# A change to a kernel

A Trainium2 kernel in raw Bass. Each change is traced through the code before it is run; then its result is given, and at the end why.

## The inputs

From the reference program:

~~~python
D_MODEL = 1024
BATCH = 1
SEQ = 512
DEPTH = 2
N_MEM = 256
N_MIXERS = 2
N_GLA = (DEPTH + 1) // 2
N_CONV = DEPTH // 2
GLA_HEADS = 4
GLA_DK = 128
GLA_DV = 256
GLA_QK = GLA_HEADS * GLA_DK
GLA_V = GLA_HEADS * GLA_DV
GLA_GATE_RANK = 16
GLA_GATE_NORM = 16.0
GLA_CHUNK = 64
CONV_CH = D_MODEL
CONV_WIDTH = 31
MEM_HEADS = 4
MEM_DH = 128
MEM_W = MEM_HEADS * MEM_DH
D_FF = 2816
ALPHA = (2 * DEPTH) ** 0.25
BETA = (8 * DEPTH) ** -0.25
LN_EPS = 1e-5
RMS_EPS = 1e-6
GLA_IN = 2 * GLA_QK + 2 * GLA_V + GLA_GATE_RANK + MEM_W
GLA_OUT_IN = GLA_V + MEM_W
CONV_IN = 2 * CONV_CH + MEM_W
CONV_OUT_IN = CONV_CH + MEM_W
kernel_name = "hybrid_gla_conformer_deepnorm_memory"
_drawn_inputs = setup_inputs
def setup_inputs(seed: int = 0) -> dict:
    key = jax.random.key(seed)
    ks = jax.random.split(key, 20)
    nrm = lambda k, shape, s: jax.random.normal(k, shape, jnp.float32) * s
    return {
        "x": nrm(ks[0], (BATCH, SEQ, D_MODEL), 1.0),
        "mem": nrm(ks[1], (BATCH, N_MEM, D_MODEL), 1.0),
        "ln_g": 1.0 + nrm(ks[2], (DEPTH, 3, D_MODEL), 0.01),
        "ln_b": nrm(ks[3], (DEPTH, 3, D_MODEL), 0.01),
        "ffn1_w_gu": nrm(ks[4], (DEPTH, D_MODEL, 2 * D_FF), D_MODEL ** -0.5),
        "ffn1_w_down": nrm(ks[5], (DEPTH, D_FF, D_MODEL), BETA * D_FF ** -0.5),
        "ffn2_w_gu": nrm(ks[6], (DEPTH, D_MODEL, 2 * D_FF), D_MODEL ** -0.5),
        "ffn2_w_down": nrm(ks[7], (DEPTH, D_FF, D_MODEL), BETA * D_FF ** -0.5),
        "mem_w_kv": nrm(ks[8], (DEPTH, D_MODEL, 2 * MEM_W), D_MODEL ** -0.5),
        "gla_w_in": nrm(ks[9], (N_GLA, D_MODEL, GLA_IN), D_MODEL ** -0.5),
        "gla_w_gate2": nrm(ks[10], (N_GLA, GLA_GATE_RANK, GLA_QK), GLA_GATE_RANK ** -0.5),
        "gla_b_gate": nrm(ks[11], (N_GLA, GLA_QK), 0.01),
        "gla_g_onorm": 1.0 + nrm(ks[12], (N_GLA, GLA_DV), 0.01),
        "gla_w_out": nrm(ks[13], (N_GLA, GLA_OUT_IN, D_MODEL), BETA * GLA_OUT_IN ** -0.5),
        "conv_w_in": nrm(ks[14], (N_CONV, D_MODEL, CONV_IN), D_MODEL ** -0.5),
        "conv_w_dw": nrm(ks[15], (N_CONV, CONV_WIDTH, CONV_CH), CONV_WIDTH ** -0.5),
        "conv_b_dw": nrm(ks[16], (N_CONV, CONV_CH), 0.01),
        "conv_ln_g": 1.0 + nrm(ks[17], (N_CONV, CONV_CH), 0.01),
        "conv_ln_b": nrm(ks[18], (N_CONV, CONV_CH), 0.01),
        "conv_w_out": nrm(ks[19], (N_CONV, CONV_OUT_IN, D_MODEL), BETA * CONV_OUT_IN ** -0.5),
    }
def setup_inputs(seed=0):
    import zlib
    import numpy as np
    out = dict(_drawn_inputs(seed))
    spreads = {}
    factors = {'gla_w_gate2': 3.108,
     'gla_b_gate': 24.252,
     'gla_g_onorm': 55.629,
     'conv_b_dw': 8.0,
     'conv_ln_g': 53.668,
     'conv_ln_b': 54.165,
     'mem': 3.328,
     'mem_w_kv': 3.24}
    for name, (base, spread) in spreads.items():
        noise = np.random.default_rng([zlib.crc32(name.encode()), seed]).standard_normal(out[name].shape)
        drawn = base * np.exp(spread * noise) if base else spread * noise
        out[name] = __import__('jax').numpy.asarray(drawn.astype(out[name].dtype))
    for name, factor in factors.items():
        out[name] = (out[name] * factor).astype(out[name].dtype)
    return out
~~~

## The kernel

This version passes the check below. Parts that the changes do not touch are left out, as marked.

~~~python
from contextlib import ExitStack
import concourse.bass as bass
from concourse import mybir
ALU = mybir.AluOpType
ACT = mybir.ActivationFunctionType
F32 = mybir.dt.float32
F32R = mybir.dt.float32r
I32 = mybir.dt.int32
AX_X = mybir.AxisListType.X
P = 128
SEQ = 512
D = 1024
DK = D // P
TB = SEQ // P
NMEM = 256
MB = NMEM // P
FF = 2816
FK = FF // P
HEADS = 4
# ... lines 20 to 25 left out
DEPTH = 2
ALPHA = (2 * DEPTH) ** 0.25
# ... lines 28 to 33 left out
ROW_G, ROW_B = 0, DEPTH * 3 * DK
# ... lines 35 to 37 left out
ROW_ONORM = ROW_GATE + HEADS
# ... lines 39 to 42 left out
GLA_N, GLA_OUT_N = 46, 62
CONV_N, CONV_OUT_N = 146, 160
# ... lines 45 to 47 left out
A_K, B_K = 4, 8
# ... lines 49 to 56 left out
def build(nc, a, out):
    kv_dram = nc.dram_tensor("kv_scratch", (DEPTH, P, 2048), F32, kind="Internal").ap()
    with ExitStack() as ctx:
# ... lines 60 to 73 left out
        whi = sb("whi", [P, 2, 8, 256], F32R)
# ... lines 75 to 87 left out
        ident = sb("ident", [P, P])
# ... lines 89 to 91 left out
        exp_last = sb("exp_last", [P, HEADS, NCH])
        xin, mem_in, mem_hi, mem_lo, kv_t, kv_v, rows_in, dw_in = views(
            ("xin", [P, TB, D], F32), ("mem_in", [P, MB, D], F32),
            ("mem_hi", [P, DK, NMEM], F32R), ("mem_lo", [P, DK, NMEM], F32R),
            ("kv_t", [P, DEPTH, 8, NMEM], F32), ("kv_v", [P, DEPTH, MB, 512], F32),
            ("rows_in", [ROWS, P], F32), ("dw_in", [WIDTH, D], F32))
        h_hi, h_lo = views(("h_hi", [P, FK, SEQ], F32R), ("h_lo", [P, FK, SEQ], F32R))
        qkv, mo_hi_g, mo_lo_g, qm_g, bk, ke, v_tok = views(
            ("qkv", [P, 16, SEQ], F32), ("mo_hi_g", [P, HEADS, SEQ], F32R), ("mo_lo_g", [P, HEADS, SEQ], F32R),
            ("qm_g", [P, HEADS, SEQ], F32), ("bk", [P, HEADS, SEQ], F32), ("ke", [P, HEADS, SEQ], F32),
            ("v_tok", [P, TB, D], F32))
        _, states, att0 = views(
            ("q_k", [P, 8, SEQ], F32), ("states", [P, 2, 7, 256], F32), ("att0", [P, TB, P], F32))
        _, r_act, _, y_lo, y_hi = views(
            ("q_k2", [P, 8, SEQ], F32), ("r_act", [P, 8, SEQ], F32), ("mo_qm", [P, 12, SEQ], F32),
            ("y_lo", [P, 8, SEQ], F32R), ("y_hi", [P, 8, SEQ], F32R))
        conv_in, qm_c, mo_hi_c, mo_lo_c, kv_c, pp_c, c_lo, cin_hi, cin_lo = views(
            ("conv_in", [P, DK, PAD + SEQ], F32), ("qm_c", [P, HEADS, SEQ], F32),
            ("mo_hi_c", [P, HEADS, SEQ], F32R), ("mo_lo_c", [P, HEADS, SEQ], F32R),
            ("kv_c", [P, 2048], F32), ("pp_c", [P, 2048], F32), ("c_lo", [P, DK, SEQ], F32R),
            ("cin_hi", [P, 2, PAD + SEQ], F32R), ("cin_lo", [P, 2, PAD + SEQ], F32R))
# ... lines 113 to 118 stand in the diff
        w_gate2 = act_out[0][0:RANK, :]
        uflat = u[:, :, :].rearrange("p k s -> p (k s)")
        kv_of = [uflat[:, 0:2048], kv_c[:, :]]
        pp_of = [uflat[:, 2048:4096], pp_c[:, :]]
        qm_of = [qm_g, qm_c]
        mo_hi_of, mo_lo_of = [mo_hi_g, mo_hi_c], [mo_lo_g, mo_lo_c]
        bank = [ctx.enter_context(nc.psum_tensor(f"bank{i}", [P, SEQ], F32)) for i in range(8)]
        rows_loaded, mem_loaded, x_loaded, consts, gate_w_loaded = (
            sem(n) for n in ("rows_loaded", "mem_loaded", "x_loaded", "consts", "gate_w_loaded"))
        raw_loaded = [sem("raw_loaded0"), sem("raw_loaded1")]
        hi_ready, lo_ready, w_used = sem("hi_ready"), sem("lo_ready"), sem("w_used")
        tr_done, tr_evac = sem("tr_done"), sem("tr_evac")
        mem_hi_ready, mem_ready = sem("mem_hi_ready"), sem("mem_ready")
        kv_evac, kvv_done, kvv_evac, kv_stored, kv_loaded = (
            sem(n) for n in ("kv_evac", "kvv_done", "kvv_evac", "kv_stored", "kv_loaded"))
# ... lines 134 to 140 left out
        centred, normed, affine_done, x_hi_ready, x_ready = (
            sem(n) for n in ("centred", "normed", "affine_done", "x_hi_ready", "x_ready"))
        gla_evac, z_mm, gate_act, gate_chain, vt_mm, v_evac, exps, prods = (
            sem(n) for n in ("gla_evac", "z_mm", "gate_act", "gate_chain", "vt_mm", "v_evac",
# ... lines 145 to 161 left out
        def _(sp):
            def load(n, s, src, free=None):
                if not isinstance(n, int) or n >= 2:
                    sp.wait_ge(lo_ready, n - 1 if free is None else free)
# ... lines 166 to 168 left out
            def ffn(f):
                layer, which = divmod(f, 2)
                w_gu = a["ffn1_w_gu" if which == 0 else "ffn2_w_gu"][layer].rearrange("(k p) n -> p k n", p=P)
                w_dn = a["ffn1_w_down" if which == 0 else "ffn2_w_down"][layer].rearrange("(k p) n -> p k n", p=P)
                n0 = FFN_N[f]
                with sp.Fori(0, FK // 2) as i:
                    load(n0 + 2 * i, 0, cols(w_gu, i * 256))
                    load(n0 + 2 * i + 1, 1, cols(w_gu, i * 256 + FF))
                n0 += FK
                with sp.Fori(0, 4) as p:
                    k = 0
                    for c, kc in enumerate(DOWN_K):
                        load(n0 + 4 * p + c, c % 2, cols(w_dn[:, k:k + kc, :], p * 256))
                        k += kc
            def out_proj(w, n0, free=None):
                w = w.rearrange("(k p) n -> p k n", p=P)
                wa, wb = w[:, B_K:B_K + A_K, :], w[:, 0:B_K, :]
# ... lines 186 to 193 left out
            def load_parameters():
                r0 = 0
                for name, rows in (("ln_g", DEPTH * 3 * DK), ("ln_b", DEPTH * 3 * DK), ("conv_b_dw", DK),
                                   ("conv_ln_g", DK), ("conv_ln_b", DK), ("gla_b_gate", HEADS), ("gla_g_onorm", 2)):
# ... lines 198 to 204 left out
            for layer in range(DEPTH):
                w = a["mem_w_kv"][layer].rearrange("(k p) n -> p k n", p=P)
                for c in range(4):
                    n = KV_N + 4 * layer + c
# ... lines 209 to 212 left out
            ffn(0)
            w = a["gla_w_in"][0].rearrange("(k p) n -> p k n", p=P)
            n = GLA_N
# ... lines 216 to 225 left out
            out_proj(a["gla_w_out"][0], GLA_OUT_N)
            ffn(1)
            ffn(2)
# ... lines 229 to 241 left out
            out_proj(a["conv_w_out"][0], CONV_OUT_N, free=DIAG_N)
            ffn(3)
# ... lines 244 to 250 left out
        def _(pool):
            def split_lo(n, s, kc=8, width=256, after_dve=False):
                pool.wait_ge(hi_ready, n + 1)
                if after_dve:
                    pool.wait_ge(lo_ready, n)
                nc.gpsimd.tensor_tensor(wlo[:, s, 0:kc, 0:width], raw[:, s, 0:kc, 0:width],
                                        whi[:, s, 0:kc, 0:width].bitcast(F32), ALU.subtract).then_inc(lo_ready, 1)
# ... lines 258 to 266 left out
            def rsqrt(ln):
                pool.wait_ge(var_ready, ln + 1)
                nc.gpsimd.tensor_tensor(rs, var, minus_half[:, 0:TB], ALU.pow).then_inc(rs_ready, 1)
            def ffn(f):
                n0 = FFN_N[f]
                split_lo(n0 + 2, 0, after_dve=True)
                split_lo(n0 + 3, 1)
                with pool.Fori(1, FK // 2 - 1) as i:
                    split_lo(n0 + 2 * i + 2, 0)
                    split_lo(n0 + 2 * i + 3, 1)
                down(n0 + FK)
            def down(n0):
                split_lo(n0, 0, 6)
                split_lo(n0 + 1, 1, 6)
                with pool.Fori(0, 3) as p:
                    for c in range(4):
                        split_lo(n0 + 4 * p + 2 + c, c % 2, DOWN_K[(c + 2) % 4])
                split_lo(n0 + 14, 0, 6)
                split_lo(n0 + 15, 1, 4)
            nc.gpsimd.memset(ones[:, :], 1.0).then_inc(consts, 1)
            nc.gpsimd.memset(ident[:, :], 0.0).then_inc(consts, 1)
            pool.wait_ge(consts, 2)
            nc.gpsimd.affine_select(out=ident[:, :], in_=ident[:, :], compare_op=ALU.not_equal, fill=1.0,
                                    base=0, pattern=[[-1, P]], channel_multiplier=1).then_inc(consts, 1)
            nc.gpsimd.memset(minus_half, -0.5).then_inc(consts, 1)
            for k in range(DK):
                pool.wait_ge(mem_hi_ready, 2 * k + 2)
                nc.gpsimd.tensor_tensor(mem_lo[:, k, :], kv_t[:, 0, k, :],
# ... lines 295 to 299 left out
            ffn(0)
            split_lo(GLA_N, 0, 8, P)
# ... lines 302 to 304 left out
            m = att_mask.rearrange("p (b i) -> p b i", b=TB)
            nc.gpsimd.affine_select(out=m, in_=m, compare_op=ALU.is_ge, fill=0.0, base=0,
                                    pattern=[[0, TB], [1, P]], channel_multiplier=-1).then_inc(gla_masks, 1)
            pool.wait_ge(gla_masks, 2)
            nc.gpsimd.memset(m[0:CHUNK, :, CHUNK:P], 0.0).then_inc(gla_masks, 1)
            split_lo(GLA_N + 2, 0, after_dve=True)
            split_lo(GLA_N + 3, 1, 8, P)
            with pool.Fori(0, 5) as i:
                split_lo(GLA_N + 4 + 2 * i, 0)
                split_lo(GLA_N + 5 + 2 * i, 1)
            split_lo(GLA_N + 14, 0)
            pool.wait_ge(rms_var, 1)
# ... lines 317 to 324 stand in the diff
            split_lo(FFN_N[2], 0)
            lo_of_x(LN_FFN[1], xlo, xhi)
            ffn(2)
            split_lo(CONV_N, 0)
            lo_of_x(LN_FFN[2], xlo, xhi)
            nc.gpsimd.memset(conv_in[:, :, 0:PAD], 0.0).then_inc(conv_pad, 1)
            def glu(i, c_evac):
                pool.wait_ge(conv_evac, c_evac)
                for t in range(2):
# ... lines 334 to 336 left out
            split_lo(n0 + 2, 0, after_dve=True)
            split_lo(n0 + 3, 1)
            glu(0, 4)
            split_lo(n0 + 4, 0)
            split_lo(n0 + 5, 1)
            glu(1, 8)
            split_lo(n0 + 6, 0)
            split_lo(n0 + 7, 1)
            split_lo(n0 + 8, 0)
            split_lo(n0 + 9, 1)
# ... lines 347 to 351 left out
            def diag_lo(g):
# ... lines 353 to 355 left out
                for t in range(2):
                    last = nc.gpsimd.tensor_tensor(
                        wlo[:, g % 2, 0:kc, t * P:(t + 1) * P],
                        ident[:, :].rearrange("p (a c) -> p a c", a=1).to_broadcast([P, kc, P]),
                        taps[:, :, t:t + 1].to_broadcast([P, kc, P]), ALU.mult)
                last.then_inc(lo_ready, 1)
            diag_lo(0)
            glu(2, 20)
            diag_lo(1)
            diag_lo(2)
            diag_lo(3)
            for c in range(3):
                split_lo(CONV_OUT_N + c, c % 2, (A_K, A_K, B_K)[c])
# ... lines 369 to 376 stand in the diff
            rsqrt(LN_FFN[3])
        @block.scalar
        def _(act):
            def split_hi(turn, s, kc=8, width=256, late=False):
                n = 2 * turn + s
                if isinstance(n, int) and n >= N_CHUNKS:
                    return
                if not isinstance(n, int) or n >= 2:
                    act.wait_ge(w_used, n - 1)
# ... lines 386 to 389 left out
                nc.scalar.copy(whi[:, s, 0:kc, 0:width], raw[:, s, 0:kc, 0:width]).then_inc(hi_ready, 1)
            def ffn_pair(f, i, nxt):
                t0 = FFN_N[f] // 2
                act.wait_ge(w_used, FFN_N[f] + 2 * i + 1)
                split_hi(t0 + i + 1, 0, 8 if nxt else DOWN_K[0], late=f == 3)
                for t in range(2):
                    if not isinstance(i, int) or f + i > 0:
                        act.wait_ge(h_done, FK * f + 2 * i)
                    nc.scalar.activation(act_out[t], bank[t][:, :], ACT.Silu).then_inc(silu_done, 1)
                act.wait_ge(w_used, FFN_N[f] + 2 * i + 2)
                split_hi(t0 + i + 1, 1, 8 if nxt else DOWN_K[1], late=f == 3)
                if isinstance(i, int) and f + i == 0:
                    act.wait_ge(kv_stored, 64)
                for t in range(2):
                    act.wait_ge(mul_done, FK * f + 2 * i + t + 1)
                    nc.scalar.copy(h_hi[:, bass.ds(2 * i + t, 1), :], act_out[t].rearrange("p (a s) -> p a s", a=1)).then_inc(h_hi_done, 1)
# ... lines 406 to 428 left out
            def out_proj(ln, n0):
                for q in range(2):
                    t0 = n0 // 2 + 2 * q
                    if q:
                        split_hi(t0 + 1, 0, B_K)
                    if ln == LN_GLA_OUT or q:
                        split_hi(t0 + 1, 1, B_K)
# ... lines 436 to 438 left out
                    split_hi(t0 + 2, 0, A_K if q == 0 else 8)
                    squares(ln, 2 * q + 1)
                    split_hi(t0 + 2, 1, A_K if q == 0 else 8)
# ... lines 442 to 464 left out
            def ffn(f):
                ffn_pair(f, 0, True)
                with act.Fori(1, FK // 2 - 1) as i:
                    ffn_pair(f, i, True)
                ffn_pair(f, FK // 2 - 1, False)
                down_pair(f, 0)
                with act.Fori(1, 3) as p:
                    down_pair(f, p)
                down_pair(f, 3, last=True)
                if f < 3:
                    norm(LN_FFN[f])
            def exps_of(m, h):
                g = HEADS * m + h
                probs = pp_of[m][:, 0:1024].rearrange("p (b m) -> p b m", b=TB)
# ... lines 479 to 481 left out
                for b in range(TB):
# ... lines 483 to 485 left out
            def probs_back(m, h):
                g = HEADS * m + h
                probs_t = pp_of[m][:, 1024:2048].rearrange("p (b s) -> p b s", b=MB)
# ... lines 489 to 492 left out
            def mo_hi_copy(m, h):
                g = HEADS * m + h
                act.wait_ge(mo_mm, g + 1)
                nc.scalar.copy(mo_hi_of[m][:, h, :], bank[7][:, :]).then_inc(mo_hi_done, 1)
            def x_part(k0):
                for k in range(k0, k0 + 4):
                    act.wait_ge(tr_done, 1 + DK + k)
                    nc.scalar.copy(u[:, k, :], bank[4 + k % 4][:, :]).then_inc(tr_evac, 1)
                    act.wait_ge(tr_evac, 1 + k)
                    nc.scalar.copy(xhi[:, k, :], u[:, k, :]).then_inc(x_hi_ready, 1)
            for k in range(DK):
                act.wait_ge(tr_done, 1 + k)
                nc.scalar.copy(kv_t[:, 0, k, :], bank[4 + k % 4][:, 0:NMEM]).then_inc(mem_hi_ready, 1)
                act.wait_ge(mem_hi_ready, 2 * k + 1)
                nc.scalar.copy(mem_hi[:, k, :], kv_t[:, 0, k, :]).then_inc(mem_hi_ready, 1)
                if k % 4 == 3:
                    split_hi(0, k // 4)
            for n in range(8):
                act.wait_ge(w_used, n + 1)
                split_hi(n // 2 + 1, n % 2)
                for t in range(2):
                    if n == 0 and t == 0:
                        act.wait_ge(mem_ready, DK)
                    nc.scalar.copy(kv_t[:, n // 4, 2 * (n % 4) + t, :], bank[2 * (n % 2) + t][:, 0:NMEM]).then_inc(kv_evac, 1)
                if n < 2:
                    x_part(4 * n)
                if n == 2:
                    act.wait_ge(tr_done, 2 * DK + 1)
                    nc.scalar.copy(prm[:, :], bank[4][:, 0:ROWS]).then_inc(tr_evac, 1)
                    act.wait_ge(tr_done, 2 * DK + 2)
                    nc.scalar.copy(w_dw[:, :], bank[5][:, 0:DK * WIDTH]).then_inc(tr_evac, 1)
                    act.wait_ge(tr_evac, DK + 2)
                    nc.scalar.copy(w_tap_hi[:, :], w_dw[:, PE_C * WIDTH:DK * WIDTH]).then_inc(tap_split, 1)
            for j in range(4):
                act.wait_ge(kvv_done, j + 1)
                nc.scalar.copy(kv_v[:, j // 2, j % 2, :], bank[4 + j][:, :]).then_inc(kvv_evac, 1)
            act.wait_ge(kvv_evac, 4)
            for layer in range(DEPTH):
                act.dma_start(kv_dram[layer, :, 0:1024],
                              kv_t[:, layer, 0:4, :].rearrange("p h m -> p (h m)")).then_inc(kv_stored, 16)
                act.dma_start(kv_dram[layer, :, 1024:2048],
                              kv_v[:, layer, :, :].rearrange("p b e -> p (b e)")).then_inc(kv_stored, 16)
            ffn(0)
            t0, n0 = GLA_N // 2, GLA_N
            act.dma_start(w_gate2, a["gla_w_gate2"][0]).then_inc(gate_w_loaded, 16)
            def step(j, kc=8, width=256):
                act.wait_ge(w_used, GLA_N + j + 1)
                split_hi(t0 + (j + 2) // 2, j % 2, kc, width)
# ... lines 541 to 549 left out
            def decays(h):
# ... lines 551 to 553 left out
                act.wait_ge(gate_chain, 3 * HEADS + 1)
# ... lines 555 to 560 left out
            def to_sbuf(dst, b):
                nc.scalar.copy(dst, bank[b][:, :]).then_inc(gla_evac, 1)
            step(0)
            nc.scalar.copy(a_t, bank[0][0:RANK, :]).then_inc(gla_evac, 1)
            step(1, 8, P)
            to_sbuf(qm_g[:, 0, :], 2)
            gate(0)
            step(2)
            to_sbuf(qm_g[:, 1, :], 0)
            to_sbuf(qm_g[:, 2, :], 1)
            gate(1)
            step(3)
            to_sbuf(qm_g[:, 3, :], 2)
# ... lines 574 to 582 stand in the diff
                        gate(3)
                elif j:
                    mo_hi_copy(0, j // 2 - 1)
# ... lines 586 to 596 stand in the diff
            kd_evac(0)
            for h in range(HEADS):
                if h + 1 < HEADS:
                    kd_evac(h + 1)
                for e, tmp in ((0, exp_a), (1, exp_b)):
                    b = bank[2 * (h % 2) + e][:, :]
                    act.wait_ge(o_mm, 2 * h + e + 1)
                    nc.scalar.copy(u[:, 2 * h + e, :], b).then_inc(o_read, 1)
                    if h:
                        act.wait_ge(ss_done, h)
                    nc.scalar.activation(tmp, b, ACT.Square).then_inc(o_read, 1)
            for j in range(4):
                step(12 + j, 8 if j < 2 else A_K)
                for t in range(2):
                    nc.scalar.activation(r_act[:, 2 * j + t, :], bank[2 * (j % 2) + t][:, :], ACT.Silu).then_inc(gla_evac, 1)
                for k in (range(0, 4) if j == 2 else range(4, 8) if j == 3 else ()):
                    if k == 6:
                        split_hi(GLA_OUT_N // 2 + 1, 0, B_K)
                    act.wait_ge(y_ready, k + 1)
                    nc.scalar.copy(y_hi[:, k, :], u[:, k, :]).then_inc(y_hi_done, 1)
            out_proj(LN_GLA_OUT, GLA_OUT_N)
            ffn(1)
            ffn(2)
            t0 = CONV_N // 2
            def conv_step(j, kc=8):
                act.wait_ge(w_used, CONV_N + j + 1)
                split_hi(t0 + (j + 2) // 2, j % 2, kc)
            def diag_hi(g):
                act.wait_ge(w_used, DIAG_N + g - 1)
                for j in range(TAPS_K[g]):
                    for t in range(2):
                        w = w_tap_hi[:, t * WIDTH + 8 * g + j:t * WIDTH + 8 * g + j + 1].bitcast(F32)
                        last = nc.scalar.activation(whi[:, g % 2, j, t * P:(t + 1) * P], ident[:, :], ACT.Copy, scale=w)
# ... lines 630 to 654 left out
            mo_hi_copy(1, 0)
# ... lines 656 to 662 left out
            act.wait_ge(w_used, DIAG_N)
            sigmoids(3)
            diag_hi(1)
            mo_hi_copy(1, 1)
# ... lines 667 to 672 left out
            mo_hi_copy(1, 2)
            exps_of(1, 3)
            split_hi(CONV_OUT_N // 2, 0, A_K)
            probs_back(1, 3)
            split_hi(CONV_OUT_N // 2, 1, A_K)
# ... lines 678 to 681 left out
            mo_hi_copy(1, 3)
            squares(LN_CONV, 2)
            split_hi(CONV_OUT_N // 2 + 1, 0, B_K)
            squares(LN_CONV, 3)
            split_hi(CONV_OUT_N // 2 + 1, 1, B_K)
            affine(LN_CONV, c_hi, ROW_CG, ROW_CB, ACT.Silu)
            out_proj(LN_CONV_OUT, CONV_OUT_N)
            ffn(3)
            ln = LN_FFN[3]
            for k in range(DK + 1):
# ... lines 692 to 696 left out
                if k:
# ... lines 698 to 701 left out
                    nc.scalar.copy(out_tok[:, j % 4, :, :],
                                   bank[j % 4][:, :].rearrange("p (b e) -> p b e", b=TB)).then_inc(fin_evac, 1)
        @block.vector
        def _(dve):
            def split_lo(n, s, kc=8, width=256):
                dve.wait_ge(hi_ready, n + 1)
                if n:
                    dve.wait_ge(lo_ready, n)
                nc.vector.tensor_tensor(wlo[:, s, 0:kc, 0:width], raw[:, s, 0:kc, 0:width],
                                        whi[:, s, 0:kc, 0:width].bitcast(F32), ALU.subtract).then_inc(lo_ready, 1)
            def ffn_pair(f, i):
                for t in range(2):
                    dve.wait_ge(w_used, FFN_N[f] + 2 * i + 2)
                    dve.wait_ge(silu_done, FK * f + 2 * i + t + 1)
                    nc.vector.tensor_tensor(act_out[t], act_out[t], bank[2 + t][:, :], ALU.mult).then_inc(mul_done, 1)
                for t in range(2):
                    dve.wait_ge(h_hi_done, FK * f + 2 * i + t + 1)
                    nc.vector.tensor_tensor(h_lo[:, bass.ds(2 * i + t, 1), :], act_out[t].rearrange("p (a s) -> p a s", a=1),
                                            h_hi[:, bass.ds(2 * i + t, 1), :].bitcast(F32),
                                            ALU.subtract).then_inc(h_done, 1)
# ... lines 722 to 742 left out
            def residual_pair(ln, p, n_used, coef, b0=0, last=False):
                for t in range(2):
# ... lines 745 to 762 left out
                    else:
                        dve.wait_ge(w_used, n_used)
# ... lines 765 to 768 left out
                    elif not (last and t == 1):
                        add_sum(ln, d)
                if not last:
                    add_square(ln, 2 * p + 1, 1)
            def residual_ffn(ln, n0):
                residual_pair(ln, 0, n0 + 4, 0.5)
                with dve.Fori(1, 3) as p:
                    residual_pair(ln, p, n0 + 4 * p + 4, 0.5)
                residual_pair(ln, 3, n0 + 16, 0.5, last=True)
# ... lines 778 to 783 stand in the diff
                for b in range(TB):
                    last = diagonal(to, values, b)
                last.then_inc(done, 1)
            def norm(ln):
                dve.wait_ge(stats_mm, ln + 1)
                nc.vector.tensor_scalar(mean_sq, bank[5][:, 0:8], 1.0 / D, None, ALU.mult).then_inc(stat_step, 1)
                dve.wait_ge(stat_step, 3 * ln + 1)
                nc.vector.tensor_tensor(sq_mean, mean_sq[:, 0:TB], mean_sq[:, 0:TB], ALU.mult).then_inc(stat_step, 1)
                diagonal(diag_mean, mean_sq, 0)
                dve.wait_ge(stat_step, 3 * ln + 2)
                nc.vector.tensor_tensor(var, mean_sq[:, TB:2 * TB], sq_mean, ALU.subtract).then_inc(stat_step, 1)
# ... lines 795 to 814 left out
            def ffn(f):
                ffn_pair(f, 0)
                with dve.Fori(1, FK // 2) as i:
                    ffn_pair(f, i)
                residual_ffn(LN_FFN[f], FFN_N[f] + FK)
                norm(LN_FFN[f])
            def maxima(m, h):
                g = HEADS * m + h
# ... lines 823 to 829 left out
            def normalise(m, h):
                g = HEADS * m + h
                probs = pp_of[m][:, 0:1024].rearrange("p (b m) -> p b m", b=TB)
# ... lines 833 to 835 left out
                for b in range(TB):
                    nc.vector.tensor_scalar(probs[:, b, :], probs[:, b, :], inv_sum[:, b:b + 1], None,
                                            ALU.mult).then_inc(p_norm, 1)
            def probs_back(m, h):
                g = HEADS * m + h
                probs_t = pp_of[m][:, 1024:2048].rearrange("p (b s) -> p b s", b=MB)
# ... lines 842 to 845 left out
            def mo_lo_part(m, h):
                dve.wait_ge(mo_hi_done, HEADS * m + h + 1)
                nc.vector.tensor_tensor(mo_lo_of[m][:, h, :], bank[7][:, :], mo_hi_of[m][:, h, :].bitcast(F32),
                                        ALU.subtract).then_inc(mo_done, 1)
            for n in range(10):
                split_lo(n, n % 2)
            ffn(0)
            split_lo(GLA_N + 1, 1, 8, P)
# ... lines 854 to 865 left out
            def decayed(h):
                dve.wait_ge(gate_chain, 3 * HEADS + 1)
                if h == 0:
                    dve.wait_ge(gla_evac, 5 + 8)
# ... lines 870 to 876 left out
                nc.vector.scalar_tensor_tensor(out=qkv[:, h, :], in0=qkv[:, h, :], scalar=GLA_SCALE, in1=exp_a,
                                               op0=ALU.mult, op1=ALU.mult).then_inc(prods, 1)
                dve.wait_ge(exps, 4 * h + 2)
                nc.vector.tensor_tensor(ke[:, h, :], qkv[:, 4 + h, :], exp_b, ALU.mult).then_inc(prods, 1)
                dve.wait_ge(exps, 4 * h + 4)
                nc.vector.tensor_tensor(qkv[:, 4 + h, :], qkv[:, 4 + h, :], exp_a, ALU.mult).then_inc(prods, 1)
# ... lines 883 to 885 left out
            for h in range(HEADS):
# ... lines 887 to 905 left out
            def mask_att(h):
# ... lines 907 to 909 left out
                nc.vector.copy_predicated(att[h % 2], att_mask.rearrange("p (b i) -> p b i", b=TB).bitcast(I32),
                                          bank[5][:, :].rearrange("p (b i) -> p b i", b=TB)).then_inc(att_evac, 1)
            mask_att(0)
            for h in range(HEADS):
# ... lines 914 to 926 left out
                if h + 1 < HEADS:
# ... lines 928 to 933 left out
            for h in range(HEADS):
                diagonals(ke[:, h, :], rms_r[:, TB * h:TB * h + TB], rms_diag)
            for h in range(HEADS):
                dve.wait_ge(rms_bcast, h + 1)
                for k in (2 * h, 2 * h + 1):
                    g = ROW_ONORM + k % 2
                    nc.vector.scalar_tensor_tensor(out=u[:, k, :], in0=u[:, k, :], scalar=prm[:, g:g + 1],
                                                   in1=bank[4 + h][:, :], op0=ALU.mult, op1=ALU.mult).then_inc(y_scaled, 1)
                for k in (2 * h, 2 * h + 1):
                    dve.wait_ge(y_scaled, k + 1)
                    dve.wait_ge(gla_evac, 21 + k + 1)
                    nc.vector.tensor_tensor(u[:, k, :], u[:, k, :], r_act[:, k, :], ALU.mult).then_inc(y_ready, 1)
                for k in (2 * h, 2 * h + 1):
# ... lines 947 to 952 stand in the diff
            ffn(1)
            split_lo(FFN_N[2] + 1, 1)
            ffn(2)
            split_lo(CONV_N + 1, 1)
            def taps(i, between):
                dve.wait_ge(glu_done, 2 * i + 2 if i < 2 else DK)
                for j in range(WIDTH):
                    for t in range(2):
# ... lines 961 to 970 left out
                    for step, *which in between.get(j, ()):
                        step(*which)
# ... lines 973 to 1009 left out
            residual_out(LN_CONV_OUT, CONV_OUT_N)
            norm(LN_CONV_OUT)
            split_lo(FFN_N[3] + 1, 1)
            ffn(3)
        @block.tensor
        def _(pe):
            def mm3(to, s, k, t, hi, lo, start, stop):
                w = slice(t * P, t * P + P)
                nc.tensor.matmul(to, whi[:, s, k, w], hi, start=start, stop=False)
                nc.tensor.matmul(to, whi[:, s, k, w], lo, start=False, stop=False)
                return nc.tensor.matmul(to, wlo[:, s, k, w], hi, start=False, stop=stop)
            def chunk(n, s, banks, ready=None):
                pe.wait_ge(lo_ready, n + 1)
                if ready is not None:
# ... lines 1024 to 1028 left out
                last.then_inc(w_used, 1)
            def by_halves(s, banks, hi, lo, ready, start):
                for k in range(DK + 1):
                    if k < DK:
                        pe.wait_ge(x_hi_ready, ready + k + 1)
                        for t, b in enumerate(banks):
                            for half in (whi, wlo):
                                nc.tensor.matmul(bank[b][:, :], half[:, s, k, t * P:t * P + P], hi[:, k, 0:SEQ],
                                                 start=(start and k == 0 and half is whi), stop=False)
                    if k:
                        pe.wait_ge(x_ready, ready + k)
                        for t, b in enumerate(banks):
                            last = nc.tensor.matmul(bank[b][:, :], whi[:, s, k - 1, t * P:t * P + P], lo[:, k - 1, :],
                                                    start=False, stop=(k == DK))
# ... lines 1043 to 1053 stand in the diff
            def down_pair(f, p):
                ln, n = LN_FFN[f], FFN_N[f] + FK + 4 * p
                first = isinstance(p, int)
                k0 = 0
                for c, kc in enumerate(DOWN_K):
                    pe.wait_ge(lo_ready, n + c + 1)
                    if first and p == 0:
                        pe.wait_ge(h_done, FK * f + k0 + kc)
                        if c == 0:
                            pe.wait_ge(silu_done, FK * (f + 1))
                    for t in range(2):
# ... lines 1065 to 1070 left out
                        if t == 1:
                            last.then_inc(w_used, 1)
                        elif c == len(DOWN_K) - 1:
                            last.then_inc(y_even, 1)
                    k0 += kc
            def shift_sum(ln):
                pe.wait_ge(y_evac, 8 * ln + 1)
                nc.tensor.matmul(bank[4][:, :], ones[:, :], u[:, 0, :], start=True, stop=True).then_inc(shift_mm, 1)
            def column_sums(c0, x, start, stop):
                for b in range(TB):
# ... lines 1081 to 1087 stand in the diff
            def sums_u(ln):
                pe.wait_ge(u_acc, 6 * ln + 6)
                column_sums(0, usum, True, False)
# ... lines 1091 to 1112 stand in the diff
                shift_sum(LN_FFN[f])
                with pe.Fori(1, 3) as p:
                    down_pair(f, p)
                down_pair(f, 3)
                stats(LN_FFN[f], (GLA_N, FFN_N[2], CONV_N, None)[f])
            def out_a(ln, n0, p, m, mo_hi, mo_lo):
                n, b0 = n0 + 4 * (p // 2) + p % 2, 2 * (p % 2)
                pe.wait_ge(lo_ready, n + 1)
                pe.wait_ge(mo_done, HEADS * (m + 1))
                if p >= 2:
                    pe.wait_ge(y_evac, 8 * ln + 2 * (p - 2) + 2)
                for t in range(2):
                    for k in range(A_K):
                        last = mm3(bank[b0 + t][:, :], p % 2, k, t, mo_hi[:, k, :], mo_lo[:, k, :], k == 0, False)
                last.then_inc(w_used, 1)
            def out_b(ln, n0, p, y_h, y_l, base):
                n, b0 = n0 + 4 * (p // 2) + 2 + p % 2, 2 * (p % 2)
                pe.wait_ge(lo_ready, n + 1)
                if p == 0 and base is not None:
                    by_halves(0, (0, 1), y_h, y_l, base, False).then_inc(w_used, 1)
                    return
                for t in range(2):
                    for k in range(B_K):
                        if p == 0 and t == 0:
                            pe.wait_ge(y_done, k + 1)
                        if p == 3 and t == 1 and k == B_K - 1:
                            sums_u(ln)
                        last = mm3(bank[b0 + t][:, :], p % 2, k, t, y_h[:, k, :], y_l[:, k, :], False, k == B_K - 1)
                    last.then_inc(w_used if t else y_even, 1)
            def scores(m, h):
                g = HEADS * m + h
                kt = kv_of[m][:, 0:1024].rearrange("p (h m) -> p h m", h=HEADS)
# ... lines 1145 to 1147 left out
                for b in range(TB):
# ... lines 1149 to 1152 left out
            def transposes(m, h):
                g = HEADS * m + h
                probs = pp_of[m][:, 0:1024].rearrange("p (b m) -> p b m", b=TB)
# ... lines 1156 to 1159 left out
                for j in range(MB):
                    for b in range(TB):
                        last = nc.tensor.transpose(bank[6 + j][:, b * P:(b + 1) * P],
                                                   probs[:, b, j * P:(j + 1) * P], ident[:, :])
                    last.then_inc(pt_mm, 1)
            def outputs(m, h):
                g = HEADS * m + h
                v = kv_of[m][:, 1024:2048].rearrange("p (b e) -> p b e", b=MB)
                probs_t = pp_of[m][:, 1024:2048].rearrange("p (b s) -> p b s", b=MB)
                pe.wait_ge(pt_evac, 2 * g + 2)
                for j in range(MB):
                    last = nc.tensor.matmul(bank[7][:, :], v[:, j, h * P:(h + 1) * P], probs_t[:, j, :],
                                            start=(j == 0), stop=(j == MB - 1))
# ... lines 1173 to 1175 left out
            for k in range(DK):
                if k >= 4:
                    pe.wait_ge(mem_hi_ready, 2 * (k - 4) + 1)
                for b in range(MB):
                    last = nc.tensor.transpose(bank[4 + k % 4][:, b * P:(b + 1) * P], mem_in[:, b, k * P:(k + 1) * P], ident[:, :])
                last.then_inc(tr_done, 1)
            def x_part(k0):
                pe.wait_ge(x_loaded, 16)
                for k in range(k0, k0 + 4):
                    if k < 4:
                        pe.wait_ge(mem_hi_ready, 2 * (k + 4) + 1)
                    else:
                        pe.wait_ge(tr_evac, k - 3)
                    for b in range(TB):
                        last = nc.tensor.transpose(bank[4 + k % 4][:, b * P:(b + 1) * P], xin[:, b, k * P:(k + 1) * P], ident[:, :])
                    last.then_inc(tr_done, 1)
            def parameters():
                pe.wait_ge(rows_loaded, 16 * 8)
                pe.wait_ge(tr_evac, 5)
                nc.tensor.transpose(bank[4][:, 0:ROWS], rows_in[:, :], ident[0:ROWS, 0:ROWS]).then_inc(tr_done, 1)
                pe.wait_ge(tr_evac, 6)
                for k in range(DK):
                    last = nc.tensor.transpose(bank[5][:, k * WIDTH:(k + 1) * WIDTH], dw_in[:, k * P:(k + 1) * P],
                                               ident[0:WIDTH, 0:WIDTH])
                last.then_inc(tr_done, 1)
            for n in range(8):
                pe.wait_ge(lo_ready, n + 1)
                if n >= 2:
                    pe.wait_ge(kv_evac, 2 * (n - 1))
                for k in range(DK):
                    if n == 0:
                        pe.wait_ge(mem_ready, k + 1)
                    for t in range(2):
                        last = mm3(bank[2 * (n % 2) + t][:, 0:NMEM], n % 2, k, t, mem_hi[:, k, :], mem_lo[:, k, :], k == 0, k == DK - 1)
                last.then_inc(w_used, 1)
                if n < 2:
# ... lines 1212 to 1226 stand in the diff
            def qkv_chunk(j):
                pe.wait_ge(gla_evac, (4, 5)[j] if j < 2 else 5 + 2 * (j - 1))
                chunk(n0 + 4 + j, j % 2, (2 * (j % 2), 2 * (j % 2) + 1))
            chunk(n0, 0, (0,), 8 * (LN_FFN[0] + 1))
            chunk(n0 + 1, 1, (2,))
            pe.wait_ge(gla_evac, 1)
            pe.wait_ge(gate_w_loaded, 16)
            gate(0)
            chunk(n0 + 2, 0, (0, 1))
            gate(1)
            pe.wait_ge(gla_evac, 2)
# ... lines 1238 to 1253 left out
            outputs(0, 1)
            scores(0, 2)
            qkv_chunk(5)
            transposes(0, 2)
            qkv_chunk(6)
            outputs(0, 2)
            scores(0, 3)
            qkv_chunk(7)
# ... lines 1262 to 1276 stand in the diff
                if h:
                    pe.wait_ge(kdt_evac, h)
                for b in range(TB):
                    last = nc.tensor.transpose(bank[4][:, b * P:(b + 1) * P], qkv[:, 4 + h, b * P:(b + 1) * P], ident[:, :])
                last.then_inc(kdt_mm, 1)
                if h:
                    pe.wait_ge(att_evac, h)
                for b in range(TB):
                    tok = slice(b * P, (b + 1) * P)
                    last = nc.tensor.matmul(bank[5][:, tok], ke[:, h, tok], qkv[:, h, tok], start=True, stop=True)
# ... lines 1287 to 1296 left out
            pe.wait_ge(v_evac, 8)
            keys_and_att(0)
            for h in range(HEADS):
                pe.wait_ge(kdt_evac, h + 1)
                state_sums(h, range(4))
                if h + 1 < HEADS:
# ... lines 1303 to 1305 left out
                for e in range(2):
# ... lines 1307 to 1310 left out
                    for b in range(TB):
                        nc.tensor.matmul(to[:, b * P:(b + 1) * P], v_tok[:, b, cols], att[h % 2][:, b, :],
                                         start=(b == 0), stop=False, skip_group_check=True)
                    for c in range(1, NCH):
# ... lines 1315 to 1317 left out
                        last = nc.tensor.matmul(to[:, tok], states[:, h % 2, c - 1, e * P:(e + 1) * P], qkv[:, h, tok],
                                                start=False, stop=(c == NCH - 1), skip_group_check=True)
                    last.then_inc(o_mm, 1)
            for j in range(4):
                if j < 2:
                    pe.wait_ge(o_read, (12, 16)[j])
                else:
                    pe.wait_ge(gla_evac, 21 + 2 * (j - 1))
                chunk(n0 + 12 + j, j % 2, (2 * (j % 2), 2 * (j % 2) + 1))
                if j == 0:
                    for h in range(HEADS):
                        pe.wait_ge(ss_done, h + 1)
                        for b in range(TB):
                            last = nc.tensor.matmul(bank[4][:, TB * h + b:TB * h + b + 1], ke[:, h, b * P:(b + 1) * P],
                                                    ones[:, 0:1], start=True, stop=True)
                    last.then_inc(rms_mm, 1)
                if j == 1:
                    for h in range(HEADS):
                        pe.wait_ge(rms_diag, h + 1)
                        nc.tensor.matmul(bank[4 + h][:, :], ones[:, :], ke[:, h, :], start=True, stop=True).then_inc(rms_bcast, 1)
            for q in range(2):
                for p in (2 * q, 2 * q + 1):
                    if q == 0:
                        pe.wait_ge(gla_evac, 27 + 2 * p)
                    out_a(LN_GLA_OUT, GLA_OUT_N, p, 0, mo_hi_g, mo_lo_g)
                for p in (2 * q, 2 * q + 1):
                    out_b(LN_GLA_OUT, GLA_OUT_N, p, y_hi, y_lo, None)
# ... lines 1345 to 1347 left out
            ffn(1)
            ffn(2)
            n0 = CONV_N
            def diag_chunk(g):
# ... lines 1352 to 1360 left out
                last.then_inc(w_used, 1)
            def conv_chunk(j, read=None):
                if read is not None:
# ... lines 1364 to 1393 left out
            out_a(LN_CONV_OUT, CONV_OUT_N, 0, 1, mo_hi_c, mo_lo_c)
            pe.wait_ge(conv_evac, 22)
            out_a(LN_CONV_OUT, CONV_OUT_N, 1, 1, mo_hi_c, mo_lo_c)
            sums_u(LN_CONV)
            stats(LN_CONV, CONV_OUT_N + 2)
            for q in range(2):
                if q:
                    for p in (2, 3):
                        out_a(LN_CONV_OUT, CONV_OUT_N, p, 1, mo_hi_c, mo_lo_c)
                for p in (2 * q, 2 * q + 1):
                    out_b(LN_CONV_OUT, CONV_OUT_N, p, c_hi, c_lo, 8 * (LN_CONV + 1))
# ... lines 1405 to 1407 left out
            ffn(3)
            for k in range(DK):
# ... lines 1410 to 1412 left out
                for b in range(TB):
                    last = nc.tensor.transpose(bank[k % 4][:, b * P:(b + 1) * P], u[:, k, b * P:(b + 1) * P], ident[:, :])
# ... lines 1415 to 1433 left out
~~~

## The check

Each version is built for the chip and then run in the instruction-level simulator with its race detector on. The run must end, and the outputs must be finite and agree with the reference within bounds. A version can fail by a data race, a semaphore race, a deadlock, NaN or inf, wrong values, a read of memory that it has not written, or a refusal by the build. The simulator fills memory that was never written with NaN and refuses most reads of bytes that still belong to an earlier tile.

## Change 1, to the kernel above

~~~diff
--- before.py
+++ after.py
@@ -113,6 +113,7 @@
         c_hi, = views(("c_hi", [P, DK, SEQ], F32R))
         out_tok, = views(("out_tok", [P, 4, TB, P], F32))
         Z_BANK = [6, 7, 3, 4]
+        V_BANK = [4, 5, 0, 1, 4, 5, 6, 7]
         att_mask, reset, exp_a, exp_b, gate_t = usum, qsum, shift, delta, rstd
         att = [att0[:, :, :], sq[0].rearrange("p (b i) -> p b i", b=TB)]
         a_t = sq[1][0:RANK, :]
@@ -317,8 +318,9 @@
             nc.gpsimd.tensor_tensor(rms_r, rms_v, minus_half, ALU.pow).then_inc(rms_rs, 1)
             split_lo(GLA_N + 15, 1)
             with pool.Fori(0, 2) as q:
-                for c in range(4):
-                    split_lo(GLA_OUT_N + 4 * q + c, c % 2, (A_K, A_K, B_K, B_K)[c])
+                split_lo(GLA_OUT_N + 4 * q, 0, A_K)
+                split_lo(GLA_OUT_N + 4 * q + 1, 1, A_K)
+                split_lo(GLA_OUT_N + 4 * q + 3, 1, B_K, after_dve=True)
             split_lo(FFN_N[1], 0)
             lo_of_x(LN_GLA_OUT, xlo, xhi)
             ffn(1)
@@ -369,8 +371,9 @@
             rsqrt(LN_CONV)
             split_lo(CONV_OUT_N + 3, 1, B_K)
             lo_of_x(LN_CONV, c_lo, c_hi)
-            for c in range(4):
-                split_lo(CONV_OUT_N + 4 + c, c % 2, (A_K, A_K, B_K, B_K)[c])
+            split_lo(CONV_OUT_N + 4, 0, A_K)
+            split_lo(CONV_OUT_N + 5, 1, A_K)
+            split_lo(CONV_OUT_N + 7, 1, B_K, after_dve=True)
             split_lo(FFN_N[3], 0)
             lo_of_x(LN_CONV_OUT, xlo, xhi)
             ffn(3)
@@ -574,9 +577,14 @@
             gate(2)
             exps_of(0, 0)
             for j in range(8):
-                step(4 + j)
+                if j < 6:
+                    step(4 + j)
+                else:
+                    act.wait_ge(w_used, GLA_N + 4 + j + 1)
                 for t in range(2):
                     to_sbuf(qkv[:, 2 * j + t, :], 2 * (j % 2) + t)
+                if j >= 6:
+                    step(4 + j)
                 if j % 2:
                     probs_back(0, j // 2)
                     if j == 1:
@@ -586,11 +594,12 @@
                     exps_of(0, j // 2)
                 if j >= 3 and j < 7:
                     decays(j - 3)
-            mo_hi_copy(0, 3)
             for e in range(8):
+                if e == 6:
+                    mo_hi_copy(0, 3)
                 act.wait_ge(vt_mm, e + 1)
                 nc.scalar.copy(v_tok[:, :, e * P:(e + 1) * P],
-                               bank[4 + e % 4][:, :].rearrange("p (b e) -> p b e", b=TB)).then_inc(v_evac, 1)
+                               bank[V_BANK[e]][:, :].rearrange("p (b e) -> p b e", b=TB)).then_inc(v_evac, 1)
             def kd_evac(h):
                 act.wait_ge(kdt_mm, h + 1)
                 nc.scalar.copy(bk[:, h, :], bank[4][:, :]).then_inc(kdt_evac, 1)
@@ -778,6 +787,8 @@
             def residual_out(ln, n0):
                 for p in range(4):
                     residual_pair(ln, p, n0 + 4 * (p // 2) + 3 + p % 2, 1.0, b0=2 * (p % 2), last=p == 3)
+                    if p == 1:
+                        split_lo(n0 + 6, 0)
             def diagonal(to, values, b):
                 return nc.vector.tensor_scalar(to[:, b * P:(b + 1) * P], ident[:, :], values[:, b:b + 1], None, ALU.mult)
             def diagonals(to, values, done):
@@ -947,6 +958,7 @@
                     dve.wait_ge(y_hi_done, k + 1)
                     nc.vector.tensor_tensor(y_lo[:, k, :], u[:, k, :], y_hi[:, k, :].bitcast(F32),
                                             ALU.subtract).then_inc(y_done, 1)
+            split_lo(GLA_OUT_N + 2, 0)
             residual_out(LN_GLA_OUT, GLA_OUT_N)
             norm(LN_GLA_OUT)
             split_lo(FFN_N[1] + 1, 1)
@@ -1043,11 +1055,13 @@
                             if k == DK and t == 0 and not start:
                                 last.then_inc(y_even, 1)
                 return last
-            def ffn_pair(f, i):
+            def ffn_pair(f, i, between=None):
                 n = FFN_N[f] + 2 * i
                 if not isinstance(i, int):
                     pe.wait_ge(silu_done, FK * f + 2 * i)
                 chunk(n, 0, (0, 1), 8 * (LN_FFN[f] if f else 0) if isinstance(i, int) else None)
+                if between is not None:
+                    between()
                 if not isinstance(i, int):
                     pe.wait_ge(mul_done, FK * f + 2 * i)
                 chunk(n + 1, 1, (2, 3))
@@ -1081,7 +1095,6 @@
                     last = nc.tensor.matmul(bank[5][:, c0 + b:c0 + b + 1], x[:, b * P:(b + 1) * P], ones[:, 0:1],
                                             start=(start and b == 0), stop=(stop and b == TB - 1), skip_group_check=True)
                 return last
-            NB = [1, 1, 4, 4]
             def keep_busy(count, w=xhi[:, 0, 0:P], x=xhi[:, 0, :]):
                 for _ in range(count):
                     nc.tensor.matmul(bank[4][:, :], w, x, start=True, stop=True)
@@ -1091,22 +1104,22 @@
             def stats(ln, n):
                 pe.wait_ge(q_acc, 6 * ln + 6)
                 column_sums(TB, qsum, False, False)
-                keep_busy(NB[0])
+                keep_busy(1)
                 pe.wait_ge(y_evac, 8 * ln + 8)
                 column_sums(0, u[:, DK - 1, :], False, False)
-                keep_busy(NB[1])
+                keep_busy(1)
                 pe.wait_ge(sq_done, 8 * ln + 8)
                 column_sums(TB, sq[1], False, True).then_inc(stats_mm, 1)
-                keep_busy(NB[2])
+                keep_busy(4)
                 pe.wait_ge(mean_diag, ln + 1)
                 nc.tensor.matmul(bank[6][:, :], ones[:, :], diag_mean, start=True, stop=True).then_inc(bcast_mm, 1)
                 pe.wait_ge(rstd_diag, ln + 1)
                 nc.tensor.matmul(bank[7][:, :], ones[:, :], diag_rstd, start=True, stop=True).then_inc(bcast_mm, 1)
                 if n is not None:
                     pe.wait_ge(lo_ready, n + 1)
-                    keep_busy(NB[3], whi[:, 0, 0, 0:P], whi[:, 0, 0:2, :])
-            def ffn(f):
-                ffn_pair(f, 0)
+                    keep_busy(4, whi[:, 0, 0, 0:P], whi[:, 0, 0:2, :])
+            def ffn(f, between=None):
+                ffn_pair(f, 0, between)
                 with pe.Fori(1, FK // 2) as i:
                     ffn_pair(f, i)
                 down_pair(f, 0)
@@ -1212,15 +1225,17 @@
                     x_part(4 * n)
                 if n == 2:
                     parameters()
-            pe.wait_ge(kv_evac, 16)
-            pe.wait_ge(tr_evac, 10)
-            for layer in range(DEPTH):
-                for j in range(MB):
-                    for h in range(HEADS):
-                        last = nc.tensor.transpose(bank[4 + 2 * layer + j][:, h * P:(h + 1) * P],
-                                                   kv_t[:, layer, 4 + h, j * P:(j + 1) * P], ident[:, :])
-                    last.then_inc(kvv_done, 1)
-            ffn(0)
+            def kv_values():
+                pe.wait_ge(kv_evac, 16)
+                pe.wait_ge(tr_evac, 10)
+                for layer in range(DEPTH):
+                    for j in range(MB):
+                        for h in range(HEADS):
+                            last = nc.tensor.transpose(bank[4 + 2 * layer + j][:, h * P:(h + 1) * P],
+                                                       kv_t[:, layer, 4 + h, j * P:(j + 1) * P], ident[:, :])
+                        last.then_inc(kvv_done, 1)
+            pe.wait_ge(kv_evac, 14)
+            ffn(0, kv_values)
             n0 = GLA_N
             def gate(h):
                 nc.tensor.matmul(bank[Z_BANK[h]][:, :], w_gate2[:, h * P:(h + 1) * P], a_t, start=True, stop=True).then_inc(z_mm, 1)
@@ -1262,15 +1277,15 @@
             transposes(0, 3)
             pe.wait_ge(p_exp, 16)
             for e in range(8):
-                pe.wait_ge(gla_evac, 5 + 8 + e + 1)
-                if e == 2:
+                pe.wait_ge(gla_evac, 5 + 8 + e + 1 if e < 2 else max(5 + 8 + e + 1, 19))
+                if 4 <= e < 6:
+                    pe.wait_ge(v_evac, e - 3)
+                if e == 6:
                     outputs(0, 3)
-                if e == 3:
+                if e == 7:
                     pe.wait_ge(mo_done, 4)
-                if e >= 4:
-                    pe.wait_ge(v_evac, e - 3)
                 for b in range(TB):
-                    last = nc.tensor.transpose(bank[4 + e % 4][:, b * P:(b + 1) * P], qkv[:, 8 + e, b * P:(b + 1) * P], ident[:, :])
+                    last = nc.tensor.transpose(bank[V_BANK[e]][:, b * P:(b + 1) * P], qkv[:, 8 + e, b * P:(b + 1) * P], ident[:, :])
                 last.then_inc(vt_mm, 1)
             def keys_and_att(h):
                 pe.wait_ge(prods, 4 * h + 4)
~~~

### Trace

1. Hunks in order.
 - `V_BANK = [4, 5, 0, 1, 4, 5, 6, 7]`: new PSUM bank list for the eight V transposes.
 - Pool, GLA out: drops lo splits of GLA_OUT_N+2 and +6; +3 and +7 gain `after_dve` (lo_ready, wlo).
 - Pool, conv out: drops CONV_OUT_N+6; +7 gains `after_dve`.
 - ACT: for j = 6, 7 `step(4 + j)` follows the two `to_sbuf`; a `w_used` wait replaces it in front.
 - ACT: `mo_hi_copy(0, 3)` moves to e == 6; evacuation reads `bank[V_BANK[e]]`.
 - DVE: `split_lo(n0 + 6, 0)` after p == 1 in `residual_out`; `split_lo(GLA_OUT_N + 2, 0)` before the GLA one.
 - PE: `ffn_pair`/`ffn` gain `between`; `NB` becomes literals.
 - PE: the kv value transposes become `kv_values`, run between the first two FFN chunks; the front wait is `kv_evac` 14.
 - PE: V transposes get new banks and waits.

2. lo_ready bookkeeping, GLA. GLA_OUT_N = 62. Is every index 62..69 split once, in order? Pool q=0: 62, 63, then 65 with `pool.wait_ge(lo_ready, n)` at 65. DVE does 64: `hi_ready` 65 and `lo_ready` 64. So 64 follows pool's 63, and 65 follows it. Pool q=1: 66, 67, then 69 waiting for lo_ready 69; DVE does 68 after lo_ready 68. FFN_N[1] = 70 is next on pool. Each value of the count has one possible producer, so no wait can be met by a stray increment.

3. Can DVE's split of 64 block something it needs? It stands after the y_lo loop. ACT makes hi 64 at `if k == 6: split_hi(GLA_OUT_N // 2 + 1, 0, B_K)`, which waits `w_used` 63, that is chunk 62 used by `out_a` p=0. That needs lo_ready 63 (pool), mo_done 4 and gla_evac 27; gla_evac is 27 after the j=2 Silu pair, before this point on ACT. PE's earlier `rms_diag` waits come from DVE work before the y products. The last y_hi copies follow hi 64 on ACT, and DVE's y_lo waits for them without holding ACT. `out_b` p=0 waits lo_ready 65, now from DVE. The chain has no way back.

4. DVE's split of 68, after `residual_pair` p=1. That pair needs w_used 66 (n0+3+1), chunk 65, split by pool after 64. Then hi 68 on ACT needs w_used 67, `out_a` p=2, which waits lo_ready 67 and y_evac 8·ln+2, produced by pair 0. ACT reaches hi 68 after `squares(ln, 1)`, whose inputs pair 1 has made, and after hi 66 and 67 (w_used 65 and 66). hi 69 needs w_used 68 from `out_a` p=3, which waits y_evac 8·ln+4, pair 1. Pool's 69 then gets lo_ready 69. No cycle. The bodies of `squares` and lines 436-438 are not printed; the printed order of the splits does not depend on them.

5. Are wlo slot 0 and raw slot 0 safe under a DVE writer? hi_ready 69 comes from ACT after w_used 67, so chunk 66, the previous slot-0 reader, has completed on PE. For 64 the same holds: w_used 63 covers chunk 62. Raw slot 0 is refilled on lo_ready n-1, which counts DVE's completion: load 66 waits for 65. Shapes: kc=8, width 256, matching B_K. Slot 0 is read by `out_b` p=0 and p=2 after lo_ready 65 and 69.

6. Conv: CONV_OUT_N = 160. `for c in range(3)` gives 160..162, then 163, then 164, 165, DVE 166 through `residual_out`, pool 167 on lo_ready 167. DVE pair 1 needs w_used 164, chunk 163. hi 166 needs w_used 165, `out_a` p=2 on y_evac +2. The `by_halves` path of `out_b` p=0 increments w_used once. It has the same shape as step 4, and FFN_N[3] on pool follows 167.

7. ACT reorder at j = 6, 7. `act.wait_ge(w_used, GLA_N + 4 + j + 1)` is 57 for j=6, matching chunk 56's increment, so bank 0/1 are complete before `to_sbuf`. step(10) then makes hi 58, step(11) hi 59. Who needs them earlier? Pool's split of 60 and PE's chunk 58 come later; `qkv_chunk(7)` uses chunk 57, whose hi is step(9) at j=5. Its wait, gla_evac 17, is met by j=5. `mo_hi_copy(0, 2)` belongs to the even branch at j=6 and still precedes probs_back(0, 3).

8. V transposes by hand. gla_evac is 5 before qkv; after j it is 7 + 2j.
 - e=0, 1: waits 14, 15, banks 4, 5, after p_exp 16, as before.
 - e=2, 3: waits max(16, 19) and max(17, 19) = 19. Banks 0, 1 last held chunk j=6, copied as increments 18 and 19. Both copies are done.
 - e=4, 5: v_evac 1 and 2, the reads of banks 4 and 5; gla_evac 19 covers 18 and 19.
 - e=6: gla_evac 20; `outputs(0, 3)` first, waiting pt_evac 8, so both halves of probs_t have left banks 6 and 7. Then bank 6 is written.
 - e=7: gla_evac 21 and mo_done 4, so DVE's and ACT's reads of bank 7 are over.
 Bank 6 has no other reader. The ISA semantics hold: fp32 transposes into fp32 banks, one bank each.

9. Can moved `mo_hi_copy(0, 3)` deadlock? ACT evacuates e=0..5 on vt_mm 1..6; PE's e ≤ 5 need only gla_evac, v_evac 1 and 2. Then ACT waits mo_mm 4, which PE issues before transpose e=6. DVE's mo_lo follows mo_hi_done, giving mo_done 4 to e=7; ACT meanwhile waits vt_mm 7, already issued. Would a mo_hi_copy placed after vt_mm 7 matter? It stands before that wait. DVE's place for `mo_lo_part(0, 3)` is in lines left out, but nothing in e=0..5 waits on DVE.

10. Later users of banks 0, 1: `o_mm` banks 2·(h%2)+e come after `pe.wait_ge(v_evac, 8)`, so ACT's reads of every V bank are over. Inputs of the later `outputs(0, 3)`, probs_t and kv in `u`, are overwritten only by the `o_mm` copies, far behind it on PE.

11. `kv_values`. KV chunk n uses banks 2·(n%2)+t; n=6 uses 0 and 1, evacuated as kv_evac 13 and 14; n=7 uses 2 and 3, as 15 and 16. FFN chunk 8 writes banks (0, 1) after wait 14: safe. Chunk 9 writes (2, 3) after `kv_values` waited 16: safe. Banks 4..7 are covered by tr_evac 10, as before. Is there a cycle? Chunk 8 needs lo_ready 9, from DVE after hi 8 at ACT's n=6 turn, and x halves made in ACT's turns 0 and 1 and by pool. ACT then finishes n=7 (hi 9 needs w_used 8), waits kvv_done 1..4, stores, and only then enters ffn(0). kv_t lies in the region h_hi and h_lo reuse, but the first h_hi copy waits kv_stored 64, downstream of kvv_done, and DVE's h_lo writes wait for h_hi_done.

12. Names: `between` is called only from the integer i=0 trip; `kv_values` is defined before `ffn(0, kv_values)`; other `ffn` calls pass None. `keep_busy` counts keep the values 1, 1, 4, 4. All printed uses of NB are gone; unseen lines cannot be judged.

13. Weighing. No access lost its ordering and no wait closes a loop. The riskiest new access is the transpose of e=2 into bank 0, closed by `max(5 + 8 + e + 1, 19)`; second is the early FFN chunk, closed by kv_evac 14. Arithmetic is unchanged, so values should agree. The forecast is that it passes; what remains is in lines left out.

Verdict before the run: it passes the check (chance of passing: 91 in 100).

### Result

The version passed the check.

## Why change 1 passed

A near version failed with a data race:

~~~text
PsumBankConflict: PSUM bank conflict (core 0): PE WRITE(bank0) and the earlier Activation READ(bank0) both use PSUM bank 0, partitions 0-31, and nothing orders them: the earlier instruction is Activation instruction #57 and engine PE is only synchronized with Activation instructions through #56.
Prior Instruction I-1141 : ACT TensorCopy out=[dt.float32@kv_t_set+3072:[[4096, 128], [1, 256]]] in=[dt.float32@bank0_set:[[512, 128], [1, 256]]]  update:S[kv_evac]++1
[cut]
~~~

From that version to this one:

~~~diff
--- before.py
+++ after.py
@@ -1235,4 +1235,5 @@
                                                        kv_t[:, layer, 4 + h, j * P:(j + 1) * P], ident[:, :])
                         last.then_inc(kvv_done, 1)
+            pe.wait_ge(kv_evac, 14)
             ffn(0, kv_values)
             n0 = GLA_N
~~~

The easiest break was the first FFN chunk. The change moved the full wait, `pe.wait_ge(kv_evac, 16)`, into `kv_values`, which runs after that chunk has written banks 0 and 1. The last readers of those banks are ACT's two copies of memory chunk n=6, numbers 13 and 14 on `kv_evac`. `pe.wait_ge(kv_evac, 14)` before `ffn(0, kv_values)` covers both; the second FFN chunk, in banks 2 and 3, comes after the wait for 16.

The near version lacks only that line. Its message names a PE write of bank 0 against an ACT read of bank 0 into `kv_t` at element 3072. That is layer 1, index 4 (2048 + 4·256), so n=6, t=0, the 13th increment. Before the FFN, PE had waited only for 12, through `pe.wait_ge(kv_evac, 2 * (n - 1))` at n=7. The chunk's `lo_ready` wait reaches ACT only through the hi split of chunk 8, which ACT issues just before that copy; this is likely the #56 of the message.

The deciding rule, in the message and on the Trainium skill's PSUM page, is that two engines using one bank and quadrant need an ordering. That page says a real collision raises an error on trn2; this version on a chip: not run.

The trace in hindsight. The forecast was right. Step 11 decided it: increments 13 and 14 for banks 0 and 1, then 16 before banks 2 and 3. The near run confirms that the wait for 14 is needed; step 13 ranked this spot second, behind the transpose of e=2, which no run isolates.

Step 8 is false at "Bank 6 has no other reader": the printed copy from `bank[4 + j]` reads it at j=2, and `Z_BANK` puts `gate(0)` there. The `pt_evac` 8 wait covers the last probability read.

Step 7 names the wrong reader on Pool: hi 58 and 59 feed Pool's splits of 58 and 59, the last trip of `with pool.Fori(0, 5) as i:`, not the split of 60; those splits wait on `hi_ready`, so the later hi only delays them.

Steps 4 and 9 rested partly on left-out lines, and step 11 took the first x split by Pool and the aliasing of `kv_t` with `h_hi` from lines left out. The simulator's pass settles those doubts for this build only.

To carry over. When a wait moves later, past work that writes some of the banks it guarded, recount which increments cover those banks' last readers and keep a wait for that count in front of the moved-up write.
